# A change to a kernel

A Trainium2 kernel in raw Bass for eight cores. Each change is traced through the code before it is run; then its result is given, and at the end why.

## The inputs

From the reference program:

~~~python
D_MODEL = 1024
BATCH = 8
SEQ = 2048
DEPTH = 2
GRID_W = 64
CTX_LEN = 256
EPS = 1e-6
A_HEADS = 4
A_HEAD_DIM = 64
A_WIDTH = 2 * A_HEADS * A_HEAD_DIM
ROPE_THETA = 10000.0
ATTN_Q_BLOCK = 128
B_HEADS = 4
B_KEY_DIM = 128
B_VAL_DIM = 128
B_KEY_TOT = B_HEADS * B_KEY_DIM
B_WIDTH = B_HEADS * B_VAL_DIM
HGRN_CHUNK = 64
C_GROUPS = 4
C_GROUP_DIM = 128
C_WIDTH = C_GROUPS * C_GROUP_DIM
C_CHUNK = 128
D_WIDTH = 512
CONV_W = 3
EVEN_SPLITS = (A_WIDTH, A_WIDTH, A_WIDTH, A_WIDTH, B_KEY_TOT, B_WIDTH, B_KEY_TOT, B_KEY_TOT, B_WIDTH)
ODD_SPLITS = (C_WIDTH, C_WIDTH, C_WIDTH, D_WIDTH, D_WIDTH, D_WIDTH, D_WIDTH)
EVEN_IN = sum(EVEN_SPLITS)
ODD_IN = sum(ODD_SPLITS)
N_EVEN = (DEPTH + 1) // 2
N_ODD = DEPTH // 2
def setup_inputs(seed: int = 0) -> dict:
    key = jax.random.key(seed)
    ks = jax.random.split(key, 20)
    nrm = lambda k, shape, s: jax.random.normal(k, shape, jnp.float32) * s
    return {
        "x": nrm(ks[0], (BATCH, SEQ, D_MODEL), 1.0),
        "c": nrm(ks[1], (BATCH, D_MODEL), 1.0),
        "ctx": nrm(ks[2], (BATCH, CTX_LEN, D_MODEL), 1.0),
        "c_ctx": nrm(ks[3], (D_MODEL,), 1.0),
        "norm_gain": 1.0 + nrm(ks[4], (DEPTH, D_MODEL), 0.02),
        "ada_w": nrm(ks[5], (DEPTH, D_MODEL, 3 * D_MODEL), D_MODEL ** -0.5),
        "ada_b": nrm(ks[6], (DEPTH, 3 * D_MODEL), 0.02),
        "even_w_in": nrm(ks[7], (N_EVEN, D_MODEL, EVEN_IN), D_MODEL ** -0.5),
        "even_w_out": nrm(ks[8], (N_EVEN, A_WIDTH + B_WIDTH, D_MODEL), (A_WIDTH + B_WIDTH) ** -0.5),
        "attn_qk_gain": 1.0 + nrm(ks[9], (N_EVEN, 2, A_HEAD_DIM), 0.02),
        "attn_lambda": nrm(ks[10], (N_EVEN, 4, A_HEAD_DIM), 0.1),
        "attn_subln_gain": 1.0 + nrm(ks[11], (N_EVEN, 2 * A_HEAD_DIM), 0.02),
        "hgrn_lb_logits": nrm(ks[12], (2, N_EVEN + 1, B_KEY_TOT), 0.5),
        "hgrn_norm_gain": 1.0 + nrm(ks[13], (N_EVEN, B_VAL_DIM), 0.02),
        "odd_w_in": nrm(ks[14], (N_ODD, D_MODEL, ODD_IN), D_MODEL ** -0.5),
        "odd_w_out": nrm(ks[15], (N_ODD, C_WIDTH + D_WIDTH, D_MODEL), (C_WIDTH + D_WIDTH) ** -0.5),
        "gmlp_v_gain": 1.0 + nrm(ks[16], (N_ODD, C_WIDTH), 0.02),
        "gmlp_w_s": nrm(ks[17], (N_ODD, C_GROUPS, C_CHUNK, C_CHUNK), C_CHUNK ** -0.5),
        "gmlp_b_s": 1.0 + nrm(ks[18], (N_ODD, C_GROUPS, C_CHUNK), 0.02),
        "conv_w": nrm(ks[19], (N_ODD, CONV_W, D_WIDTH), CONV_W ** -0.5),
    }
~~~

## The kernel

This version passes the check below. Parts that the changes do not touch are left out, as marked.

~~~python
import numpy as np
import concourse.bass as bass
import concourse.mybir as mybir
from concourse.bass_utils import run_bass_kernel_spmd
from concourse.alu_op_type import AluOpType as ALU
F32 = mybir.dt.float32
BF16 = mybir.dt.bfloat16
AF = mybir.ActivationFunctionType
AX = mybir.AxisListType
D = 1024
SEQ = 2048
CTX = 256
NT = SEQ + CTX
EPS = 1e-6
LAM_INIT = 0.8 - 0.6 * 1.0
ENGINES = ("pe", "act", "dve", "pool", "sp")
class Waits:
    def __init__(self, engine):
        self.engine = engine
        self.reached = {}
    def wait_ge(self, sem, value):
        if value > self.reached.get(sem.name, 0):
            self.reached[sem.name] = value
            self.engine.wait_ge(sem, value)
    def at(self, instruction, sem, value):
        if value > self.reached.get(sem.name, 0):
            self.reached[sem.name] = value
            instruction._wait_ge(sem, value)
        return instruction
class Use:
    def __init__(self, bank, full, before, after):
        self.bank = bank
        self.full = full
        self.before = before
        self.after = after
# ... lines 36 to 38 left out
        self.through = [0] * 8
        self.turn = 0
    def take(self, bank, readers=1):
        before = self.through[bank]
# ... lines 43 to 46 left out
        bank = banks[self.turn % len(banks)]
# ... lines 48 to 52 left out
        self.top = 0
# ... lines 54 to 62 left out
    def f32(self, *shape):
        n = int(np.prod(shape))
        off = self.top
        self.top += n
        assert self.top <= self.n, ("arena overflow", self.top, self.n)
        return self.view(self.ap[:, off:off + n], shape)
    def bf16(self, *shape):
        n = int(np.prod(shape))
        nw = (n + 1) // 2
        off = self.top
        self.top += nw
        assert self.top <= self.n, ("arena overflow", self.top, self.n)
        return self.view(self.ap[:, off:off + nw].bitcast(BF16)[:, 0:n], shape)
# ... lines 76 to 78 left out
    engine, w = k.eng[e], k.w[e]
# ... lines 80 to 84 left out
ADA_FIRST = (2, 3, 0, 1)
ADA_LATER = ((0, 4), (0, 5), (1, 0), (1, 1), (1, 2), (1, 3), (1, 4), (1, 5))
def load_ada(k, out, l, n, sem):
    k.pool.dma_start(out=out, in_=k.adaw_d[l].rearrange("(k p) n -> p k n", p=128)[:, :, n * 512:(n + 1) * 512]).then_inc(sem, 16)
# ... lines 89 to 95 stand in the diff
            sp.dma_start(out=k.cs, in_=k.cs_d).then_inc(s["adab"], 16)
def pool_ada(k):
    pool, s = k.pool, k.s
    for i, n in enumerate(ADA_FIRST):
        load_ada(k, k.wada[i], 0, n, s["wada%d" % i])
    for g in (1, 2, 0, 3):
        pool.dma_start(out=k.wA[g], in_=k.ewA_d.rearrange("(k p) n -> p k n", p=128)[:, :, g * 512:(g + 1) * 512]).then_inc(s["wA%d" % g], 16)
    pool.memset(k.mh, -0.5)
    pool.memset(k.vaug[:, :, :, 128:130], 1.0)
def act_ada(k):
# ... lines 106 to 122 stand in the diff
    w.wait_ge(s["adab"], 32)
    for p in range(2):
        for half in range(2):
            to, of = slice(32 * half, 32 * half + 32), slice(64 * p + 32 * (1 - half), 64 * p + 32 * (1 - half) + 32)
            g_to = k.gqk[:, 64 * p + 32 * half:64 * p + 32 * half + 32].unsqueeze(1).to_broadcast([128, 16, 32])
            g_of = k.gqk[:, of].unsqueeze(1).to_broadcast([128, 16, 32])
            dve.tensor_tensor(out=k.tabC[:, :, p, to], in0=k.cs[:, :, 0:32], in1=g_to, op=ALU.mult)
            dve.scalar_tensor_tensor(out=k.tabS[:, :, p, to], in0=k.cs[:, :, 32:64], scalar=1.0 if half else -1.0, in1=g_of, op0=ALU.mult, op1=ALU.mult).then_inc(s["tab"], 1)
    dve.tensor_scalar(out=k.gS, in0=k.gS, scalar1=1.0 - LAM_INIT, scalar2=None, op0=ALU.mult)
    dve.tensor_tensor(out=k.lamb[:, 0:64], in0=k.lamb[:, 0:64], in1=k.lamb[:, 64:128], op=ALU.mult)
    dve.tensor_tensor(out=k.lamb[:, 128:192], in0=k.lamb[:, 128:192], in1=k.lamb[:, 192:256], op=ALU.mult).then_inc(s["lam"], 1)
# ... lines 134 to 164 stand in the diff
def with_q(t):
    return max(0, t - 1)
def qss_before(t):
    return 2 * t + max(0, t - 2)
def act_square_x(k, t):
    act, w, s = k.act, k.w["act"], k.s
    w.wait_ge(s["nsq"], t)
    sq = act.activation(out=k.junk, in_=k.xt[t % 3], func=AF.Square, accum_out=k.ssx[:, t:t + 1])
    w.at(sq, s["xt%d" % (t % 3)], 16 * (t // 3 + 1))
    sq.then_inc(s["nsq"], 1)
def sp_proj(k):
    sp, w, s = k.sp, k.w["sp"], k.s
# ... lines 177 to 187 stand in the diff
            w.wait_ge(s["hT"], t)
            w.wait_ge(s["xb"], t + 1)
            for c in range(8):
                mm = pe.transpose(out=pt[:, c, :], in_=k.xb[t % 2][:, c * 128:(c + 1) * 128], identity=k.identB)
            mm.then_inc(s["tr"], 1)
        if 0 <= step - 1 < N_TOK:
            t = step - 1
            lhs = k.hT[:, :, t * 128:(t + 1) * 128]
            b = 2 * (t % 2)
            w.wait_ge(s["hT"], t + 1)
            w.wait_ge(s["qk_read"], t - 1)
# ... lines 199 to 205 left out
            mm.then_inc(s["qk"], 1)
            w.wait_ge(s["wA2"], 16)
            w.wait_ge(s["v_out"], t)
# ... lines 209 to 211 left out
            if t >= 2:
                w.wait_ge(s["wA3"], 16)
                w.wait_ge(s["g_out"], t - 2)
# ... lines 215 to 231 stand in the diff
            ev.then_inc(s["hT"], 1)
        if step + 2 < N_TOK:
            act_square_x(k, step + 2)
        if 0 <= step - 1 < N_TOK:
            t = step - 1
            b, lo = 2 * (t % 2), 0 if t >= 2 else 512
            w.wait_ge(s["qss"], qss_before(t - 1) + 1 if t else 0)
            sq = act.activation(out=k.sq[:, lo:1024], in_=k.psum[:, b:b + 2, :].rearrange("p b n -> p (b n)")[:, lo:1024], func=AF.Square)
            w.at(sq, s["qk"], t + 1)
            sq.then_inc(s["sqk"], 1)
            ev = act.copy(out=k.vaug[:, t, :, 0:128], in_=k.bank(4).rearrange("p (h n) -> p h n", n=128))
            w.at(ev, s["v"], t + 1)
            ev.then_inc(s["v_out"], 1)
            if t >= 2:
# ... lines 246 to 261 stand in the diff
            w.wait_ge(s["qk_read"], t + 1)
            w.wait_ge(s["rope_add"], with_q(t))
            w.wait_ge(s["qss"], qss_before(t + 1))
            w.wait_ge(s["qktr"], t - 1)
            f = dve.tensor_tensor(out=k.qkb[t % 2][:, 64 * lo:1024].rearrange("p (g n) -> p g n", n=64), in0=k.qc[t % 2][:, 64 * lo:1024].rearrange("p (g n) -> p g n", n=64),
# ... lines 267 to 305 stand in the diff
        if 0 <= step + 1 < N_TOK:
            t = step + 1
            r = 1 if t < 2 else 0
            w.wait_ge(s["tr"], t - 1)
            w.wait_ge(s["nmod"], t + 1)
            pool.tensor_tensor(out=k.xb[t % 2], in0=k.xt[t % 3], in1=k.bc[r][:, 0:D], op=ALU.add).then_inc(s["xb"], 1)
        if step + 2 < N_TOK:
            t = step + 2
            w.wait_ge(s["nsq"], t + 1)
            pool.tensor_scalar(out=k.ssx[:, t:t + 1], in0=k.ssx[:, t:t + 1], scalar1=1.0 / D, scalar2=EPS, op0=ALU.mult, op1=ALU.add).then_inc(s["nrs"], 1)
            w.wait_ge(s["nrs"], 2 * t + 1)
            pool.tensor_tensor(out=k.rsx[:, t:t + 1], in0=k.ssx[:, t:t + 1], in1=k.mh[:, 0:1], op=ALU.pow).then_inc(s["nrs"], 1)
# ... lines 318 to 329 stand in the diff
def acc_bank(m, t):
    return (m * 4 + t) // 3
def acc_of(k, m, t):
    c = ((m * 4 + t) % 3) * 130
    return k.psum[:, acc_bank(m, t), c:c + 130]
# ... lines 335 to 338 left out
def sp_attn(k):
    sp, w, s = k.sp, k.w["sp"], k.s
    w.wait_ge(s["qkT"], N_TOK)
    sp.dma_start(out=k.grow2[0:1, :], in_=k.ng_d[1:2, :]).then_inc(s["grow2"], 16)
    for n, (l, c) in enumerate(ADA_LATER):
        w.wait_ge(s["row2"], later_rows(n - 1))
        sp.dma_start(out=k.bias2[n % 2][0:1, :], in_=k.adab_d[l:l + 1, c * 512:(c + 1) * 512]).then_inc(s["bias%d" % (n % 2)], 16)
        if n >= 1:
            w.wait_ge(s["row2"], later_rows(n))
            sp.dma_start(out=k.mods_d[0:1, (n - 1) * 512:n * 512], in_=k.row2[(n - 1) % 2][0:1, :]).then_inc(s["mods%d" % ((n - 1) % 2)], 16)
    w.wait_ge(s["row2"], later_rows(8))
    sp.dma_start(out=k.mods_d[0:1, 7 * 512:8 * 512], in_=k.row2[1][0:1, :]).then_inc(s["mods1"], 16)
    for p in range(2):
        w.wait_ge(s["mods%d" % p], 64)
    sp.dma_start(out=k.gate_bc[0], in_=k.mods_d[0, 0:D].partition_broadcast(128)).then_inc(s["gate_bc"], 16)
# ... lines 354 to 359 stand in the diff
        mm = pe.matmul(k.bank(3 + 2 * (g % 2) + m), lhsT=k.qkT[rows, 4 + b // 4, j * 128:(j + 1) * 128], rhs=k.qkT[rows, b // 4, q0:q0 + 512], start=True, stop=True)
        w.at(mm, s["exp"], g - 1)
    mm.then_inc(s["score"], 1)
def pe_yt(k, b):
    pe, w, s = k.pe, k.w["pe"], k.s
    pyt = k.bank_bf(7)[:, 0:512].rearrange("p (t c) -> p t c", c=128)
    n = later_chunk(b + 1)
    if n is not None:
        w.wait_ge(s["row2"], later_rows(n + 1))
    w.wait_ge(s["yT"], b)
    w.wait_ge(s["ep_y"], 5 * (b + 1))
    for t in range(4):
        mm = pe.transpose(out=pyt[:, t, :], in_=k.ep_y[:, (b % 2) * 4 + t, :], identity=k.identB)
# ... lines 373 to 385 stand in the diff
                first = (m * 4 + t) % 3 == 0
                if j == 0 and b > 0 and (m, t) == (1, 2):
                    pe_score(k, g + 3)
                mm = pe.matmul(acc_of(k, m, t)[:, 0:129], lhsT=k.Et[g % 3][:, m * 512 + t * 128:m * 512 + (t + 1) * 128], rhs=k.vaug[:, j, b // 4, 0:129],
                               start=(j == 0 and first), stop=(j == N_KEYS - 1), skip_group_check=True)
                if j == 0 and first and b > 0:
                    w.at(mm, s["acc"], 3 * (b - 1) + acc_bank(m, t) + 1)
        mm.then_inc(s["pv"], 1)
        n = later_chunk(b)
        if n is not None and j < 8:
# ... lines 396 to 398 left out
            mm = pe.matmul(k.bank(7)[0:1, :], lhsT=k.csT[:, j, 0:1], rhs=k.wa2[n % 2][:, j, :], start=(j == 0), stop=(j == 7))
            if j == 7:
                mm.then_inc(s["ada_mm"], 1)
        if b > 0 and j == 13:
            pe_yt(k, b - 1)
def act_attn(k):
    act, w, s = k.act, k.w["act"], k.s
    w.wait_ge(s["lam"], 2)
    act.activation(out=k.lamt[:, 2:4], in_=k.lamt[:, 0:2], func=AF.Exp).then_inc(s["lam_exp"], 1)
    for g in range(N_UNITS):
        w.wait_ge(s["pv"], g - 2)
# ... lines 410 to 415 stand in the diff
    dve.scalar_tensor_tensor(out=k.lamt[:, 4:5], in0=k.lamt[:, 3:4], scalar=-LAM_INIT, in1=k.lamt[:, 2:3], op0=ALU.add, op1=ALU.subtract).then_inc(s["lam"], 1)
    for b in range(N_BLOCKS):
        h, i = divmod(b, 4)
        acc = k.accS.rearrange("p (a c) -> p a c", c=130)
        w.wait_ge(s["pv"], N_KEYS * (b + 1))
        for bank, n in ((0, 390), (1, 390), (2, 260)):
# ... lines 422 to 424 left out
        dve.reciprocal(out=es[:, 0:8].unsqueeze(2), in_=acc[:, :, 128:129]).then_inc(s["ep"], 1)
# ... lines 426 to 433 left out
        for t in range(4):
            sl = (b % 2) * 4 + t
            w.wait_ge(s["ep"], 19 * b + 3 + t)
            dve.scalar_tensor_tensor(out=k.ep_f[:, 2 * sl + 1, :], in0=acc[:, t, 0:128], scalar=es[:, t:t + 1], in1=k.ep_f[:, 2 * sl, :], op0=ALU.mult, op1=ALU.add).then_inc(s["ep"], 1)
# ... lines 438 to 443 left out
        dve.tensor_scalar(out=es[:, 8:12], in0=es[:, 8:12], scalar1=1.0 / 128, scalar2=EPS, op0=ALU.mult, op1=ALU.add).then_inc(s["ep"], 1)
# ... lines 445 to 447 left out
            dve.scalar_tensor_tensor(out=k.ep_f[:, 2 * sl, :], in0=k.ep_f[:, 2 * sl + 1, :], scalar=es[:, 12 + t:13 + t], in1=k.gS, op0=ALU.mult, op1=ALU.mult).then_inc(s["ep"], 1)
        n = later_chunk(b + 1)
        if n is not None:
# ... lines 451 to 457 stand in the diff
                w.wait_ge(s["grow2"], 16)
                w.wait_ge(s["row2"], later_rows(n) + 1)
                add = dve.scalar_tensor_tensor(out=row, in0=row, scalar=1.0, in1=k.grow2[0:1, (c - 2) * 512:(c - 1) * 512], op0=ALU.add, op1=ALU.mult)
            add.then_inc(s["row2"], 1)
        w.wait_ge(s["ytr"], b + 1)
        dve.tensor_copy(out=k.yT[:, h, i * 512:(i + 1) * 512], in_=k.bank_bf(7)[:, 0:512]).then_inc(s["yT"], 1)
def pool_attn(k):
    pool, w, s = k.pool, k.w["pool"], k.s
    w.wait_ge(s["qkT"], N_TOK)
    for n in range(2):
        load_ada(k, k.wa2[n], ADA_LATER[n][0], ADA_LATER[n][1], s["wa2%d" % n])
    load_wvg(k)
# ... lines 470 to 476 stand in the diff
        pool.tensor_tensor(out=es[:, 12:16], in0=es[:, 8:12], in1=k.mh[:, 0:4], op=ALU.pow).then_inc(s["ep_y"], 1)
        w.wait_ge(s["ytr"], b - 1)
        for t in range(4):
# ... lines 480 to 543 left out
class HgrnUses:
# ... lines 545 to 548 left out
    def step(self, what, a, i):
# ... lines 550 to 578 left out
def sp_hgrn_consts(k):
    sp, w, s = k.sp, k.w["sp"], k.s
    w.wait_ge(s["score"], 8 * N_KEYS)
    for d in range(2):
        for e in range(2):
            sp.dma_start(out=k.lbl[:, d, e, :], in_=k.lbl_d[d, e].rearrange("(h p) -> p h", p=128), allow_slow_non_contiguous=True).then_inc(s["lbl"], 16)
    sp.dma_start(out=k.tri, in_=k.tri_d).then_inc(s["bconst"], 16)
    sp.dma_start(out=k.smask, in_=k.smask_d).then_inc(s["bconst"], 16)
    sp.dma_start(out=k.hgT, in_=k.hg_d.rearrange("(p o) -> p o", o=1), allow_slow_non_contiguous=True).then_inc(s["bconst"], 16)
def pe_hgrn(k):
# ... lines 589 to 592 left out
    for what, a, i in hgrn_order():
# ... lines 594 to 651 left out
        elif what == "U":
# ... lines 653 to 659 left out
            for d in range(2):
                c0 = block_tokens(pair_blocks(p)[d])[0] // 64
                for n, c in enumerate(group_chunks(i, d)):
                    half = c % 2
                    rows = slice(64 * half, 64 * half + 64)
# ... lines 665 to 693 left out
def act_hgrn(k):
# ... lines 695 to 699 left out
    for what, a, i in hgrn_order():
# ... lines 701 to 703 left out
        if what == "v":
            u = of["v", 0, i]
            w.wait_ge(s["full%d" % u.bank], u.full)
            act.copy(out=k.vtok[:, i, :], in_=k.bank(u.bank)).then_inc(s["free%d" % u.bank], 1)
# ... lines 708 to 711 left out
        elif what == "T":
# ... lines 713 to 719 left out
            act.copy(out=kt[:, :, 0:nt // 128, :], in_=pk[:, :, 0:nt // 128, :]).then_inc(s["free%d" % u.bank], 1)
# ... lines 721 to 745 left out
        elif what == "E":
            w.wait_ge(s["marg"], a + 1)
            for d in range(2):
                b = pair_blocks(p)[d]
                c0 = block_tokens(b)[0] // 64
                lo, hi = (0, nt // 64) if p else ((1, 4) if d == 0 else (0, 3))
# ... lines 752 to 754 left out
                act.activation(out=k.m[d][:, c0 + lo:c0 + hi], in_=k.marg[par][:, d, lo:hi], func=AF.Exp).then_inc(s["m"], 1)
# ... lines 756 to 762 left out
        elif what == "q":
            for d in range(2):
# ... lines 765 to 768 left out
                act.copy(out=k.qf[:, (b - 1) * 512:b * 512], in_=k.bank(u.bank)).then_inc(s["free%d" % u.bank], 1)
# ... lines 770 to 782 left out
def dve_hgrn(k):
# ... lines 784 to 790 left out
    dve.tensor_scalar(out=k.lbv[:, 0, :, :], in0=k.lbv[:, 0, :, :], scalar1=1.0, scalar2=None, op0=ALU.add).then_inc(s["lb_add"], 1)
# ... lines 792 to 795 left out
    dve.tensor_scalar(out=k.lbv[:, 2, :, :], in0=k.lbv[:, 0, :, :], scalar1=-1.0, scalar2=None, op0=ALU.add).then_inc(s["lbv"], 1)
    w.wait_ge(s["lbv"], 1)
    for what, a, i in hgrn_order():
# ... lines 799 to 803 left out
        if what == "mid":
# ... lines 805 to 816 left out
            dve.tensor_tensor(out=k.lall[:, 0:nch].unsqueeze(2), in0=G3[1][:, :, 63:64], in1=lfb[:, :, 63:64], op=ALU.add).then_inc(s["mid1"], 1)
            w.wait_ge(s["mid1"], a + 1)
            lo = 0 if p else 1
            dve.tensor_tensor(out=marg[:, 0, lo:nch].unsqueeze(2), in0=G3[0][:, lo:nch, 31:32], in1=k.lstb[0][:, cf + lo - 1:cf + nch - 1].unsqueeze(2), op=ALU.add)
            dve.tensor_tensor(out=k.lall[:, 8:8 + nch].unsqueeze(2), in0=k.lall[:, 0:nch].unsqueeze(2), in1=G3[1][:, :, 31:32], op=ALU.subtract).then_inc(s["mid2"], 1)
# ... lines 822 to 958 left out
def sp_wo0(k):
    sp, w, s = k.sp, k.w["sp"], k.s
# ... lines 961 to 964 left out
        sp.dma_start(out=k.o_stg[c % 3], in_=k.ewout_d[c * 128:(c + 1) * 128, :]).then_inc(s["wos%d" % (c % 3)], 16)
def sp_tail(k):
    sp, w, s = k.sp, k.w["sp"], k.s
# ... lines 968 to 973 left out
        sp.dma_start(out=k.o_xt[t], in_=k.x_d[t * 128:(t + 1) * 128, :]).then_inc(s["oxt%d" % t], 16)
    sp.dma_start(out=k.gate_bc[1], in_=k.mods_d[0, 3 * D:4 * D].partition_broadcast(128)).then_inc(s["gate_bc"], 16)
    sp.dma_start(out=k.bc1, in_=k.mods_d[0, D:3 * D].partition_broadcast(128)).then_inc(s["bc1"], 16)
    sp.dma_start(out=k.wsF, in_=k.ws_d.rearrange("g t s -> t g s")).then_inc(s["cconst"], 16)
    sp.dma_start(out=k.bsT, in_=k.bs_d.rearrange("g t -> t g"), allow_slow_non_contiguous=True).then_inc(s["cconst"], 16)
    sp.dma_start(out=k.vgS, in_=k.vg_d.partition_broadcast(128)).then_inc(s["cconst"], 16)
    for t in range(3):
        sp.dma_start(out=k.cwT[:, :, t], in_=k.cw_d[t].rearrange("(j p) -> p j", p=128), allow_slow_non_contiguous=True).then_inc(s["cw"], 16)
    for t in range(N_TILES):
        for u in us.o[t]:
            w.wait_ge(s["free%d" % u.bank], u.after)
        if t + 2 < N_TILES:
            sp.dma_start(out=k.o_xt[t % 2], in_=k.x_d[(t + 2) * 128:(t + 3) * 128, :]).then_inc(s["oxt%d" % (t % 2)], 16)
        sp.dma_start(out=k.out_d[t * 128:(t + 1) * 128, :], in_=k.xnew[t % 3]).then_inc(s["xst%d" % (t % 3)], 16)
    for c in range(8):
# ... lines 989 to 992 left out
        sp.dma_start(out=k.o_stg[c % 3], in_=k.owout_d[c * 128:(c + 1) * 128, :]).then_inc(s["wos%d" % (c % 3)], 16)
# ... lines 994 to 996 left out
    for i in range(4):
        sp.dma_start(out=k.xr[i], in_=k.out_d[i * 128:(i + 1) * 128, :]).then_inc(s["xr%d" % i], 16)
    for i in range(N_TILES):
        for u in uc.out[i]:
            w.wait_ge(s["free%d" % u.bank], u.after)
        sp.dma_start(out=k.out_d[i * 128:(i + 1) * 128, :], in_=k.xr[i % 4]).then_inc(s["store%d" % (i % 4)], 16)
        if i >= 1 and i + 3 < N_TILES:
            w.wait_ge(s["store%d" % ((i - 1) % 4)], 16 * ((i - 1) // 4 + 1))
            sp.dma_start(out=k.xr[(i - 1) % 4], in_=k.out_d[(i + 3) * 128:(i + 4) * 128, :]).then_inc(s["xr%d" % ((i - 1) % 4)], 16)
    for p in range(4):
        w.wait_ge(s["store%d" % p], 64)
def pe_tail(k):
# ... lines 1009 to 1011 left out
    for t in range(N_TILES + 3):
# ... lines 1013 to 1055 left out
        if 0 <= t - 1 < N_TILES:
            i, u = t - 1, us.t[t - 1]
            pt = k.bank_bf(u.bank).rearrange("p (j c) -> p j c", c=128)
# ... lines 1059 to 1063 left out
def act_tail(k):
# ... lines 1065 to 1067 left out
    for t in range(N_TILES + 3):
        if 0 <= t - 2 < N_TILES:
            i, u = t - 2, us.t[t - 2]
            pt = k.bank_bf(u.bank).rearrange("p (j c) -> p j c", c=128)
            ev = act.copy(out=k.h1[:, :, i * 128:(i + 1) * 128], in_=pt)
            w.at(ev, s["full%d" % u.bank], u.full)
            ev.then_inc(s["free%d" % u.bank], 1)
        if t < N_TILES:
            w.wait_ge(s["free%d" % us.o[t][0].bank], us.o[t][0].after)
            sq = act.activation(out=k.xm[t % 2], in_=k.xnew[t % 3], func=AF.Square, accum_out=k.t_stat[:, 0, t:t + 1])
            w.at(sq, s["free%d" % us.o[t][1].bank], us.o[t][1].after)
            sq.then_inc(s["t_sum"], 1)
        if 0 <= t - 2 < N_TILES:
# ... lines 1081 to 1084 left out
            ev = act.activation(out=k.c_gu[p], in_=k.bank(us.u[i].bank), func=AF.Gelu)
            w.at(ev, s["full%d" % us.u[i].bank], us.u[i].full)
            ev.then_inc(s["free%d" % us.u[i].bank], 1)
            w.wait_ge(s["c_vn"], i - 1)
            ev = act.activation(out=k.c_gv[p], in_=k.bank(us.v[i].bank), func=AF.Gelu)
            w.at(ev, s["full%d" % us.v[i].bank], us.v[i].full)
            ev.then_inc(s["free%d" % us.v[i].bank], 1)
            w.wait_ge(s["c_u"], i - 1)
            ev = act.activation(out=k.c_sg[p], in_=k.bank(us.g[i].bank), func=AF.Tanh, scale=0.5)
            w.at(ev, s["full%d" % us.g[i].bank], us.g[i].full)
            ev.then_inc(s["free%d" % us.g[i].bank], 1)
        if 0 <= t - 3:
            i, u = t - 3, us.y[t - 3]
            ev = act.copy(out=k.yT[:, 0:4, i * 128:(i + 1) * 128], in_=k.bank_bf(u.bank)[:, 0:512].rearrange("p (g c) -> p g c", c=128))
            w.at(ev, s["full%d" % u.bank], u.full)
            ev.then_inc(s["free%d" % u.bank], 1)
def dve_tail(k):
    dve, w, s = k.dve, k.w["dve"], k.s
    us = TailUses(k.bk["dve"])
    for t in range(N_TILES + 3):
        if t < N_TILES:
            for n in range(2):
# ... lines 1107 to 1112 left out
                dve.tensor_tensor(out=k.xnew[t % 3][:, n * 512:(n + 1) * 512], in0=k.bank(u.bank), in1=k.o_xt[t % 2][:, n * 512:(n + 1) * 512], op=ALU.add).then_inc(s["free%d" % u.bank], 1)
# ... lines 1114 to 1116 left out
        if 0 <= t - 3:
# ... lines 1118 to 1123 left out
            for g in range(4):
                ev = dve.scalar_tensor_tensor(out=k.c_y[i % 2][:, g * 128:(g + 1) * 128], in0=ps[:, g, :], scalar=k.bsT[:, g:g + 1], in1=k.c_gu[i % 2][:, g * 128:(g + 1) * 128], op0=ALU.add, op1=ALU.mult)
            ev.then_inc(s["free%d" % u.bank], 1)
# ... lines 1127 to 1131 left out
        if 0 <= t - 2 < N_TILES:
# ... lines 1133 to 1140 left out
            dve.tensor_scalar(out=k.c_st[:, i, 1:2], in0=k.c_st[:, i, 0:1], scalar1=1.0 / 512, scalar2=EPS, op0=ALU.mult, op1=ALU.add).then_inc(s["c_ms"], 1)
            w.wait_ge(s["free%d" % u.bank], u.after - 1)
            dve.scalar_tensor_tensor(out=sg, in0=sg, scalar=1.0, in1=k.bank(u.bank), op0=ALU.add, op1=ALU.mult).then_inc(s["free%d" % u.bank], 1)
            w.wait_ge(s["c_rs"], i + 1)
            dve.scalar_tensor_tensor(out=k.c_vn[i % 2], in0=gv, scalar=k.c_st[:, i, 2:3], in1=k.vgS, op0=ALU.mult, op1=ALU.mult).then_inc(s["c_vn"], 1)
def pool_tail(k):
# ... lines 1147 to 1152 left out
    for t in range(N_TILES + 2):
        if t < N_TILES:
            w.wait_ge(s["t_sum"], t + 1)
            pool.tensor_scalar(out=k.t_stat[:, 1, t:t + 1], in0=k.t_stat[:, 0, t:t + 1], scalar1=1.0 / D, scalar2=EPS, op0=ALU.mult, op1=ALU.add).then_inc(s["t_ms"], 1)
            w.wait_ge(s["t_ms"], t + 1)
            pool.tensor_tensor(out=k.t_stat[:, 2, t:t + 1], in0=k.t_stat[:, 1, t:t + 1], in1=k.mhalf, op=ALU.pow).then_inc(s["t_rstd"], 1)
# ... lines 1159 to 1161 left out
            pool.tensor_tensor(out=k.xm[t % 2], in0=k.xs[t % 2], in1=k.bc1[:, 0:D], op=ALU.add).then_inc(s["xm"], 1)
# ... lines 1163 to 1166 left out
        if 0 <= t - 2:
            i = t - 2
            w.wait_ge(s["c_ms"], i + 1)
            pool.tensor_tensor(out=k.c_st[:, i, 2:3], in0=k.c_st[:, i, 1:2], in1=k.mhalf, op=ALU.pow).then_inc(s["c_rs"], 1)
# ... lines 1171 to 1208 left out
def act_conv(k):
# ... lines 1210 to 1212 left out
    for n in range(17):
        if n < 16:
# ... lines 1215 to 1217 left out
            ev = act.copy(out=k.d_csb[n % 2], in_=k.bank(u.bank))
            w.at(ev, s["full%d" % u.bank], u.full)
            ev.then_inc(s["free%d" % u.bank], 1)
# ... lines 1221 to 1225 left out
        if n < 16:
# ... lines 1227 to 1229 left out
            ev = act.activation(out=k.d_sgd[n % 2], in_=k.bank(u.bank), func=AF.Silu)
            w.at(ev, s["full%d" % u.bank], u.full)
            ev.then_inc(s["free%d" % u.bank], 1)
def dve_conv(k):
# ... lines 1234 to 1236 left out
    for n in range(17):
# ... lines 1238 to 1244 left out
        if n >= 1:
            m = n - 1
            w.wait_ge(s["conv0"], m + 1)
            dve.scalar_tensor_tensor(out=k.cvt[m % 4], in0=zcols(k, m, 1), scalar=k.cwT[:, m // 4, 1:2], in1=k.cvt[m % 4], op0=ALU.mult, op1=ALU.add).then_inc(s["conv1"], 1)
# ... lines 1249 to 1254 left out
        if n >= 1:
# ... lines 1256 to 1258 left out
            dve.scalar_tensor_tensor(out=k.cvt[m % 4], in0=zcols(k, m, 2), scalar=k.cwT[:, m // 4, 2:3], in1=k.cvt[m % 4], op0=ALU.mult, op1=ALU.add).then_inc(s["conv2"], 1)
# ... lines 1260 to 1264 left out
    for i in range(N_TILES):
        for n in range(2):
# ... lines 1267 to 1270 left out
            dve.tensor_tensor(out=xr, in0=k.bank(u.bank), in1=xr, op=ALU.add).then_inc(s["free%d" % u.bank], 1)
# ... lines 1272 to 1292 left out
def lay_out(k, nc):
    NW = (nc.sbuf_bytes_remaining - 2048) // 4
    AR = Arena(nc.alloc_sbuf_tensor("arena", [128, NW], F32).ap())
    k.hT = AR.bf16(8, NT)
# ... lines 1297 to 1299 left out
    k.identF, k.cvT, k.gqk, k.lamb, k.gS = AR.f32(128), AR.f32(8, 2), AR.f32(128), AR.f32(256), AR.f32(128)
    PACK = AR.top - PK
    AR.top = PK
    k.pack = AR.f32(PACK)
    k.identB = AR.bf16(128)
# ... lines 1305 to 1307 left out
    AR.top = GB + D
    k.lbl, k.tri, k.smask, k.hgT = AR.f32(2, 2, 4), AR.f32(2, 128), AR.f32(512), AR.f32(1)
    assert AR.top <= P_TOP
    AR.top = P_TOP
    k.wA = [AR.bf16(8, 512) for _ in range(4)]
    QK = AR.top
    k.qkT = AR.bf16(8, NT)
    k.vaug = AR.bf16(18, 4, 130)
    GA = AR.top
    k.gateA = AR.bf16(16, 512)
    k.lamt, k.mh = AR.f32(8), AR.f32(16)
    k.csT = AR.bf16(8, 2)
    T = AR.top
    k.ssx, k.rsx = AR.f32(18), AR.f32(18)
    k.qss, k.qrs = [AR.f32(16) for _ in range(2)], [AR.f32(16) for _ in range(2)]
    T1 = AR.top
# ... lines 1324 to 1334 stand in the diff
    AR.top = GB
    k.bc[0] = AR.f32(2 * D)
    AR.top = GA + 2 * D
    k.bc[1] = AR.f32(2 * D)
    AR.top = YT
    k.tabC, k.tabS = AR.f32(16, 2, 64), AR.f32(16, 2, 64)
# ... lines 1341 to 1351 stand in the diff
    AR.top = P_TOP
    k.Smid = [AR.bf16(32, 128) for _ in range(2)]
    AR.top = P_TOP
# ... lines 1355 to 1377 left out
    AR.top = 0
# ... lines 1379 to 1381 left out
    AR.top = 0
    wD23 = [AR.bf16(4, 8, 128) for _ in range(2)]
    AR.top = P_TOP
# ... lines 1385 to 1390 left out
    AR.top = XT
    k.wD = [wD0, AR.bf16(4, 8, 128)] + wD23
    AR.top = WB
    k.o_wo = [AR.bf16(D) for _ in range(6)]
    Z = AR.top
    AR.top = HG_TOP
    k.o_wo += [AR.bf16(D) for _ in range(2)]
    AR.top = Z
# ... lines 1399 to 1415 left out
    AR.top = Z
# ... lines 1417 to 1453 left out
def sp_program(k):
# ... lines 1455 to 1458 left out
    stage_end(k, "sp")
    sp_wo0(k)
    sp_tail(k)
def build(debug=False):
    nc = bass.Bass("TRN2", target_bir_lowering=False)
    k = Kernel()
    def din(name, shape, dt=F32):
        return nc.dram_tensor(name, list(shape), dt, kind="ExternalInput").ap()
# ... lines 1467 to 1473 stand in the diff
    k.ewA_d = din("even_w_A", [D, 2048])
    k.ewB_d = din("even_w_B", [4, 128, 3 * 8 * 128])
    k.ewV_d = din("even_w_V", [128, 8 * 512])
    k.ewG_d = din("even_w_G", [128, 8 * 512])
    k.ewout_d = din("even_w_out", [D, D])
    k.lbl_d = din("lb_logits", [2, 2, 512])
    k.hg_d = din("hgrn_g", [128])
    k.owC_d = din("odd_w_C", [128, 3 * 8 * 512])
    k.owD_d = din("odd_w_D", [4, 128, 4 * 8 * 128])
    k.owout_d = din("odd_w_out", [D, D])
# ... lines 1484 to 1493 left out
    k.psum = nc.alloc_psum_tensor("psum", [128, 8, 512], F32).ap()
    k.bank = lambda i: k.psum[:, i, :]
    k.bank_bf = lambda i: k.psum[:, i, :].bitcast(BF16)
    k.s = Semaphores(nc)
    k.pe, k.act, k.dve, k.pool, k.sp = nc.tensor, nc.scalar, nc.vector, nc.gpsimd, nc.sync
# ... lines 1499 to 1507 left out
def _consts():
# ... lines 1509 to 1512 left out
    rows = SEQ // 64
    row = np.repeat(np.arange(rows, dtype=f32), 64)
# ... lines 1515 to 1527 left out
    _CONST.update(identF=ident, cos_sin=np.ascontiguousarray(cos_sin), tri=tri, smask=smask)
    return _CONST
def make_in_maps(x, c, ctx, c_ctx, norm_gain, ada_w, ada_b, even_w_in, even_w_out, attn_qk_gain,
                 attn_lambda, attn_subln_gain, hgrn_lb_logits, hgrn_norm_gain, odd_w_in, odd_w_out,
                 gmlp_v_gain, gmlp_w_s, gmlp_b_s, conv_w):
    f = lambda a: np.ascontiguousarray(np.asarray(a, dtype=np.float32))
    ewin = f(even_w_in)[0]
    rows = lambda a: f(a.reshape(8, 128, -1).transpose(1, 0, 2).reshape(128, -1))
    ewB = f(np.stack([np.concatenate([rows(ewin[:, g * 512 + h * 128:g * 512 + (h + 1) * 128]) for g in (4, 6, 7)], axis=1) for h in range(4)]))
    owin = f(odd_w_in)[0]
    owC = f(np.concatenate([rows(owin[:, g * 512:(g + 1) * 512]) for g in range(3)], axis=1))
# ... lines 1539 to 1545 stand in the diff
    ident = const.pop("identF")
    shared.update(const)
    vecs = np.tile(np.concatenate([f(attn_qk_gain)[0].reshape(128), f(attn_lambda)[0].reshape(256), f(attn_subln_gain)[0]])[None], (128, 1))
    x = f(x)
# ... lines 1550 to 1566 left out
~~~

## The check

Each version is built for the chip and then run in the instruction-level simulator with its race detector on. The run must end, and the outputs must be finite and agree with the reference within bounds. A version can fail by a data race, a semaphore race, a deadlock, NaN or inf, wrong values, a read of memory that it has not written, or a refusal by the build. The simulator fills memory that was never written with NaN and refuses most reads of bytes that still belong to an earlier tile.

## Change 1, to the kernel above

~~~diff
--- before.py
+++ after.py
@@ -89,7 +89,7 @@
 def sp_ada(k):
     sp, w, s = k.sp, k.w["sp"], k.s
     sp.dma_start(out=k.pack, in_=k.pack_d).then_inc(s["consts"], 16)
-    sp.dma_start(out=k.adab[0:2, :], in_=k.rows_d).then_inc(s["adab"], 16)
+    sp.dma_start(out=k.adab, in_=k.rows_d.partition_broadcast(128)).then_inc(s["adab"], 16)
     for t in range(3):
         sp.dma_start(out=k.xt[t], in_=norm_source(k, t)).then_inc(s["xt%d" % t], 16)
         if t == 0:
@@ -106,17 +106,15 @@
     act, w, s = k.act, k.w["act"], k.s
     w.wait_ge(s["consts"], 16)
     act.activation(out=k.csT, in_=k.cvT, func=AF.Silu).then_inc(s["csT"], 1)
-    for i, n in enumerate(ADA_FIRST):
-        if i < 2:
-            act_square_x(k, i)
-        w.wait_ge(s["bc_mm"], 2 * i + 1)
-        act.copy(out=k.bc[1][:, n * 512:(n + 1) * 512], in_=k.bank(4 + (2 * i) % 4)).then_inc(s["bc_ctx"], 1)
+    for t in range(2):
+        act_square_x(k, t)
 def dve_ada(k):
     dve, w, s = k.dve, k.w["dve"], k.s
     w.wait_ge(s["consts"], 16)
     dve.tensor_copy(out=k.identB, in_=k.identF)
+    w.wait_ge(s["csT"], 1)
     for r in range(2):
-        cp = dve.tensor_copy(out=k.sel[0:2, r, :], in_=k.identF[0:2, r:r + 1].to_broadcast([2, 128]))
+        cp = dve.tensor_copy(out=k.csB[:, r, :, :], in_=k.csT[:, :, r:r + 1].to_broadcast([128, 8, 128]))
     cp.then_inc(s["tab"], 1)
     dve.tensor_scalar(out=k.gqk[:, 0:64], in0=k.gqk[:, 0:64], scalar1=0.125, scalar2=None, op0=ALU.mult).then_inc(s["tab"], 1)
     w.wait_ge(s["tab"], 2)
@@ -134,31 +132,29 @@
     w.wait_ge(s["lam"], 1)
     dve.tensor_reduce(out=k.lamt[:, 0:1], in_=k.lamb[:, 0:64], op=ALU.add, axis=AX.X)
     dve.tensor_reduce(out=k.lamt[:, 1:2], in_=k.lamb[:, 128:192], op=ALU.add, axis=AX.X).then_inc(s["lam"], 1)
+    dve.tensor_scalar(out=k.adab[:, D:2 * D], in0=k.adab[:, D:2 * D], scalar1=1.0, scalar2=None, op0=ALU.add).then_inc(s["row"], 1)
+    w.wait_ge(s["row"], 1)
     for i, n in enumerate(ADA_FIRST):
-        row = k.Rrow[0:2, n * 512:(n + 1) * 512]
-        w.wait_ge(s["ada_mm"], i + 1)
-        add = dve.tensor_tensor(out=row, in0=k.bank(i)[0:2, :], in1=k.adab[0:2, n * 512:(n + 1) * 512], op=ALU.add)
-        if n >= 2:
-            add.then_inc(s["row"], 1)
-            w.wait_ge(s["row"], 2 * i + 1)
-            add = dve.scalar_tensor_tensor(out=row, in0=row, scalar=1.0, in1=k.adab[0:2, n * 512 + D:(n + 1) * 512 + D], op0=ALU.add, op1=ALU.mult)
-        add.then_inc(s["row"], 1)
-        w.wait_ge(s["bc_mm"], 2 * i + 2)
-        dve.tensor_copy(out=k.bc[0][:, n * 512:(n + 1) * 512], in_=k.bank(4 + (2 * i + 1) % 4)).then_inc(s["bc_x"], 1)
+        cols = slice(n * 512, (n + 1) * 512)
+        for r in (1, 0):
+            m = 2 * i + 1 - r
+            w.wait_ge(s["ada_mm"], m + 1)
+            add = dve.tensor_tensor(out=k.bc[r][:, cols], in0=k.bank(m), in1=k.adab[:, cols], op=ALU.add)
+            if n < 2:
+                add.then_inc(s["bc"], 1)
+            else:
+                add.then_inc(s["row"], 1)
+                w.wait_ge(s["row"], m + 2)
+                dve.tensor_tensor(out=k.bc[r][:, cols], in0=k.bc[r][:, cols], in1=k.adab[:, D + n * 512:D + (n + 1) * 512], op=ALU.mult).then_inc(s["bc"], 1)
 def pe_ada(k):
     pe, w, s = k.pe, k.w["pe"], k.s
-    w.wait_ge(s["csT"], 1)
+    w.wait_ge(s["tab"], 1)
     for i, n in enumerate(ADA_FIRST):
         w.wait_ge(s["wada%d" % i], 16)
-        for c in range(8):
-            mm = pe.matmul(k.bank(i)[0:2, :], lhsT=k.csT[:, c, :], rhs=k.wada[i][:, c, :], start=(c == 0), stop=(c == 7))
-        mm.then_inc(s["ada_mm"], 1)
-        w.wait_ge(s["tab"], 1)
-        w.wait_ge(s["row"], (2, 4, 5, 6)[i])
         for r in (1, 0):
-            m = 2 * i + (1 - r)
-            w.wait_ge(s["bc_ctx" if r else "bc_x"], i - 1)
-            pe.matmul(k.bank(4 + m % 4), lhsT=k.sel[0:2, r, :], rhs=k.Rrow[0:2, n * 512:(n + 1) * 512], start=True, stop=True).then_inc(s["bc_mm"], 1)
+            for c in range(8):
+                mm = pe.matmul(k.bank(2 * i + 1 - r), lhsT=k.csB[:, r, c, :], rhs=k.wada[i][:, c, :], start=(c == 0), stop=(c == 7))
+            mm.then_inc(s["ada_mm"], 1)
 N_TOK = 18
 def norm_source(k, t):
     return k.ctx_d[t * 128:(t + 1) * 128, :] if t < 2 else k.x_d[(t - 2) * 128:(t - 1) * 128, :]
@@ -177,11 +173,24 @@
     for t in range(3, N_TOK):
         w.wait_ge(s["xb"], t - 2)
         sp.dma_start(out=k.xt[t % 3], in_=norm_source(k, t)).then_inc(s["xt%d" % (t % 3)], 16)
+def pe_qk_transpose(k, t):
+    pe, w, s = k.pe, k.w["pe"], k.s
+    pt = k.bank_bf(7).rearrange("p (c n) -> p c n", n=128)
+    w.wait_ge(s["qkT"], t)
+    w.wait_ge(s["qkb"], t + 1)
+    for c in range(0 if t >= 2 else 4, 8):
+        mm = pe.transpose(out=pt[:, c, :], in_=k.qkb[t % 2][:, c * 128:(c + 1) * 128], identity=k.identB)
+    mm.then_inc(s["qktr"], 1)
+def act_qk_out(k, t):
+    act, w, s = k.act, k.w["act"], k.s
+    lo = 0 if t >= 2 else 4
+    ev = act.copy(out=k.qkT[:, lo:8, t * 128:(t + 1) * 128], in_=k.bank_bf(7).rearrange("p (c n) -> p c n", n=128)[:, lo:8, :])
+    w.at(ev, s["qktr"], t + 1)
+    ev.then_inc(s["qkT"], 1)
 def pe_proj(k):
     pe, w, s = k.pe, k.w["pe"], k.s
-    w.wait_ge(s["bc_ctx"], 4)
-    w.wait_ge(s["bc_x"], 4)
-    for step in range(N_TOK + 2):
+    w.wait_ge(s["bc"], 8)
+    for step in range(N_TOK + 1):
         if step < N_TOK:
             t = step
             pt = k.bank_bf(6).rearrange("p (c n) -> p c n", n=128)
@@ -215,17 +224,11 @@
                 for c in range(8):
                     mm = pe.matmul(k.bank(5), lhsT=lhs[:, c, :], rhs=k.wA[3][:, c, :], start=(c == 0), stop=(c == 7))
                 mm.then_inc(s["g"], 1)
-        if 0 <= step - 2:
-            t = step - 2
-            pt = k.bank_bf(7).rearrange("p (c n) -> p c n", n=128)
-            w.wait_ge(s["qkT"], t)
-            w.wait_ge(s["qkb"], t + 1)
-            for c in range(0 if t >= 2 else 4, 8):
-                mm = pe.transpose(out=pt[:, c, :], in_=k.qkb[t % 2][:, c * 128:(c + 1) * 128], identity=k.identB)
-            mm.then_inc(s["qktr"], 1)
+        if 0 <= step - 3:
+            pe_qk_transpose(k, step - 3)
 def act_proj(k):
     act, w, s = k.act, k.w["act"], k.s
-    for step in range(N_TOK + 2):
+    for step in range(N_TOK + 1):
         if step < N_TOK:
             ev = act.copy(out=k.hT[:, :, step * 128:(step + 1) * 128], in_=k.bank_bf(6).rearrange("p (c n) -> p c n", n=128))
             w.at(ev, s["tr"], step + 1)
@@ -246,16 +249,45 @@
                 ev = act.activation(out=k.gateA[:, t - 2, :], in_=k.bank(5), func=AF.Silu)
                 w.at(ev, s["g"], t - 1)
                 ev.then_inc(s["g_out"], 1)
-        if 0 <= step - 2:
-            t = step - 2
-            lo = 0 if t >= 2 else 4
-            ev = act.copy(out=k.qkT[:, lo:8, t * 128:(t + 1) * 128], in_=k.bank_bf(7).rearrange("p (c n) -> p c n", n=128)[:, lo:8, :])
-            w.at(ev, s["qktr"], t + 1)
-            ev.then_inc(s["qkT"], 1)
+        if 0 <= step - 3:
+            act_qk_out(k, step - 3)
 def dve_proj(k):
     dve, w, s = k.dve, k.w["dve"], k.s
     w.wait_ge(s["tab"], 6)
     for step in range(-1, N_TOK + 2):
+        if step + 1 < N_TOK:
+            t = step + 1
+            r = 1 if t < 2 else 0
+            w.wait_ge(s["bc"], 8)
+            m = dve.scalar_tensor_tensor(out=k.xt[t % 3], in0=k.xt[t % 3], scalar=k.rsx[:, t:t + 1], in1=k.bc[r][:, D:2 * D], op0=ALU.mult, op1=ALU.mult)
+            w.at(m, s["nrs"], 2 * t + 2)
+            m.then_inc(s["nmod"], 1)
+        if 0 <= step - 1 < N_TOK:
+            t = step - 1
+            b, lo = 2 * (t % 2), 0 if t >= 2 else 8
+            pq = k.psum[:, b:b + 2, :].rearrange("p b (g n) -> p b g n", n=64)
+            c4 = k.qc[t % 2].rearrange("p (b g n) -> p b g n", b=2, n=64)
+            d4 = k.qd.rearrange("p (b g n) -> p b g n", b=2, n=64)
+            w.wait_ge(s["qkb"], t - 1)
+            red = dve.tensor_reduce(out=k.qss[t % 2][:, lo:16], in_=k.sq[:, 64 * lo:1024].rearrange("p (g n) -> p g n", n=64), op=ALU.add, axis=AX.X)
+            w.at(red, s["sqk"], t + 1)
+            red.then_inc(s["qss"], 1)
+            if t >= 2:
+                for p in range(2):
+                    dve.tensor_tensor(out=c4[:, p], in0=pq[:, p], in1=k.tabC[:, t - 2, p, :].unsqueeze(1).to_broadcast([128, 8, 64]), op=ALU.mult)
+            w.wait_ge(s["qss"], qss_before(t) + 1)
+            dve.tensor_scalar(out=k.qss[t % 2][:, lo:16], in0=k.qss[t % 2][:, lo:16], scalar1=1.0 / 64, scalar2=EPS, op0=ALU.mult, op1=ALU.add).then_inc(s["qss"], 1)
+            if t < 2:
+                dve.tensor_tensor(out=c4[:, 1], in0=pq[:, 1], in1=k.gqk[:, 64:128].unsqueeze(1).to_broadcast([128, 8, 64]), op=ALU.mult).then_inc(s["qk_read"], 1)
+            else:
+                w.wait_ge(s["rope_add"], with_q(t) - 1)
+                for p in range(2):
+                    for half in range(2):
+                        d = dve.tensor_tensor(out=d4[:, p, :, 32 * half:32 * half + 32], in0=pq[:, p, :, 32 - 32 * half:64 - 32 * half],
+                                              in1=k.tabS[:, t - 2, p, 32 * half:32 * half + 32].unsqueeze(1).to_broadcast([128, 8, 32]), op=ALU.mult)
+                d.then_inc(s["qk_read"], 1)
+                w.wait_ge(s["qk_read"], t + 1)
+                dve.tensor_tensor(out=k.qc[t % 2][:, 512:1024], in0=k.qc[t % 2][:, 512:1024], in1=k.qd[:, 512:1024], op=ALU.add).then_inc(s["qss"], 1)
         if 0 <= step - 2:
             t = step - 2
             lo = 0 if t >= 2 else 8
@@ -267,39 +299,6 @@
                                   in1=k.qrs[t % 2][:, lo:16].unsqueeze(2).to_broadcast([128, 16 - lo, 64]), op=ALU.mult)
             w.at(f, s["qrs"], t + 1)
             f.then_inc(s["qkb"], 1)
-        if step + 1 < N_TOK:
-            t = step + 1
-            r = 1 if t < 2 else 0
-            w.wait_ge(s["bc_ctx" if r else "bc_x"], 4)
-            m = dve.scalar_tensor_tensor(out=k.xt[t % 3], in0=k.xt[t % 3], scalar=k.rsx[:, t:t + 1], in1=k.bc[r][:, D:2 * D], op0=ALU.mult, op1=ALU.mult)
-            w.at(m, s["nrs"], 2 * t + 2)
-            m.then_inc(s["nmod"], 1)
-        if 0 <= step - 1 < N_TOK:
-            t = step - 1
-            b, lo = 2 * (t % 2), 0 if t >= 2 else 8
-            red = dve.tensor_reduce(out=k.qss[t % 2][:, lo:16], in_=k.sq[:, 64 * lo:1024].rearrange("p (g n) -> p g n", n=64), op=ALU.add, axis=AX.X)
-            w.at(red, s["sqk"], t + 1)
-            red.then_inc(s["qss"], 1)
-            w.wait_ge(s["qkb"], t - 1)
-            pq = k.psum[:, b:b + 2, :].rearrange("p b (g n) -> p b g n", n=64)
-            c4 = k.qc[t % 2].rearrange("p (b g n) -> p b g n", b=2, n=64)
-            if t < 2:
-                dve.tensor_tensor(out=c4[:, 1], in0=pq[:, 1], in1=k.gqk[:, 64:128].unsqueeze(1).to_broadcast([128, 8, 64]), op=ALU.mult).then_inc(s["qk_read"], 1)
-            else:
-                d4 = k.qd.rearrange("p (b g n) -> p b g n", b=2, n=64)
-                for p in range(2):
-                    dve.tensor_tensor(out=c4[:, p], in0=pq[:, p], in1=k.tabC[:, t - 2, p, :].unsqueeze(1).to_broadcast([128, 8, 64]), op=ALU.mult)
-                w.wait_ge(s["rope_add"], with_q(t) - 1)
-                for p in range(2):
-                    for half in range(2):
-                        d = dve.tensor_tensor(out=d4[:, p, :, 32 * half:32 * half + 32], in0=pq[:, p, :, 32 - 32 * half:64 - 32 * half],
-                                              in1=k.tabS[:, t - 2, p, 32 * half:32 * half + 32].unsqueeze(1).to_broadcast([128, 8, 32]), op=ALU.mult)
-                d.then_inc(s["qk_read"], 1)
-            w.wait_ge(s["qss"], qss_before(t) + 1)
-            dve.tensor_scalar(out=k.qss[t % 2][:, lo:16], in0=k.qss[t % 2][:, lo:16], scalar1=1.0 / 64, scalar2=EPS, op0=ALU.mult, op1=ALU.add).then_inc(s["qss"], 1)
-            if t >= 2:
-                w.wait_ge(s["qk_read"], t + 1)
-                dve.tensor_tensor(out=k.qc[t % 2][:, 512:1024], in0=k.qc[t % 2][:, 512:1024], in1=k.qd[:, 512:1024], op=ALU.add).then_inc(s["qss"], 1)
 def pool_proj(k):
     pool, w, s = k.pool, k.w["pool"], k.s
     for step in range(-2, N_TOK + 1):
@@ -318,12 +317,12 @@
         if 0 <= step - 1 < N_TOK:
             t = step - 1
             lo = 0 if t >= 2 else 8
+            w.wait_ge(s["qss"], qss_before(t) + 2)
+            w.wait_ge(s["qkb"], t - 1)
+            pool.tensor_tensor(out=k.qrs[t % 2][:, lo:16], in0=k.qss[t % 2][:, lo:16], in1=k.mh[:, lo:16], op=ALU.pow).then_inc(s["qrs"], 1)
             if t >= 2:
                 w.wait_ge(s["qk_read"], t + 1)
                 pool.tensor_tensor(out=k.qc[t % 2][:, 0:512], in0=k.qc[t % 2][:, 0:512], in1=k.qd[:, 0:512], op=ALU.add).then_inc(s["rope_add"], 1)
-            w.wait_ge(s["qss"], qss_before(t) + 2)
-            w.wait_ge(s["qkb"], t - 1)
-            pool.tensor_tensor(out=k.qrs[t % 2][:, lo:16], in0=k.qss[t % 2][:, lo:16], in1=k.mh[:, lo:16], op=ALU.pow).then_inc(s["qrs"], 1)
 N_BLOCKS = 16
 N_KEYS = 18
 N_UNITS = N_BLOCKS * N_KEYS
@@ -354,6 +353,7 @@
 def pe_score(k, g):
     pe, w, s = k.pe, k.w["pe"], k.s
     b, j = divmod(g, N_KEYS)
+    w.wait_ge(s["qkT"], max(j + 1, 6) if b == 0 else N_TOK)
     q0 = CTX + (b % 4) * 512
     for m in range(2):
         rows = slice(64 * m, 64 * m + 64)
@@ -373,13 +373,19 @@
     mm.then_inc(s["ytr"], 1)
 def pe_attn(k):
     pe, w, s = k.pe, k.w["pe"], k.s
-    w.wait_ge(s["qkT"], N_TOK)
+    w.wait_ge(s["v_out"], N_TOK)
+    w.wait_ge(s["g_out"], N_TOK - 2)
+    w.wait_ge(s["hT"], N_TOK)
+    w.wait_ge(s["qk_read"], N_TOK)
     for g in range(2):
         pe_score(k, g)
+    pe_qk_transpose(k, N_TOK - 2)
     for g in range(N_UNITS):
         b, j = divmod(g, N_KEYS)
         if g + 2 < N_UNITS and (j != 1 or b == 0):
             pe_score(k, g + 2)
+        if g == 9:
+            pe_qk_transpose(k, N_TOK - 1)
         w.wait_ge(s["exp"], g + 1)
         for m in range(2):
             for t in range(4):
@@ -410,6 +416,10 @@
         e = act.activation(out=k.Et[g % 3], in_=k.psum[:, 3 + 2 * (g % 2):5 + 2 * (g % 2), :].rearrange("p b n -> p (b n)"), func=AF.Exp)
         w.at(e, s["score"], g + 1)
         e.then_inc(s["exp"], 1)
+        if g == 1:
+            act_qk_out(k, N_TOK - 2)
+        if g == 10:
+            act_qk_out(k, N_TOK - 1)
 def dve_attn(k):
     dve, w, s = k.dve, k.w["dve"], k.s
     w.wait_ge(s["lam_exp"], 1)
@@ -451,7 +461,7 @@
             row, (l, c) = k.row2[n % 2][0:1, :], ADA_LATER[n]
             w.wait_ge(s["bias%d" % (n % 2)], 16 * (n // 2 + 1))
             w.wait_ge(s["mods%d" % (n % 2)], 16 * (n // 2))
-            w.wait_ge(s["ada_mm"], 5 + n)
+            w.wait_ge(s["ada_mm"], 9 + n)
             add = dve.tensor_tensor(out=row, in0=k.bank(7)[0:1, :], in1=k.bias2[n % 2][0:1, :], op=ALU.add)
             if l == 1 and c in (2, 3):
                 add.then_inc(s["row2"], 1)
@@ -470,7 +480,7 @@
     for b in range(N_BLOCKS):
         n = later_chunk(b)
         if n is not None and n + 2 < len(ADA_LATER):
-            w.wait_ge(s["ada_mm"], 5 + n)
+            w.wait_ge(s["ada_mm"], 9 + n)
             load_ada(k, k.wa2[n % 2], ADA_LATER[n + 2][0], ADA_LATER[n + 2][1], s["wa2%d" % (n % 2)])
         es = k.ep_s[b % 2]
         w.wait_ge(s["ep"], 19 * b + 15)
@@ -1324,11 +1334,8 @@
     k.sq, k.qc, k.qd = AR.f32(1024), [AR.f32(1024) for _ in range(2)], AR.f32(1024)
     assert AR.top == T1 + 4 * D
     k.qkb, k.junk = [AR.bf16(1024) for _ in range(2)], AR.bf16(1024)
-    k.sel = AR.f32(2, 128)
     AR.top = T1
-    k.adab, k.cs = AR.f32(3 * D), AR.f32(16, 64)
-    AR.top = GA
-    k.Rrow = AR.f32(2 * D)
+    k.adab, k.cs, k.csB = AR.f32(3 * D), AR.f32(16, 64), AR.bf16(2, 8, 128)
     AR.top = QK
     k.wada = [AR.bf16(8, 512) for _ in range(4)]
     k.bc = [None, None]
@@ -1341,11 +1348,11 @@
     k.xt, k.xb = [AR.f32(D) for _ in range(3)], [AR.bf16(D) for _ in range(2)]
     assert AR.top <= YT + 4 * SEQ
     AR.top = T
-    k.Et = [AR.bf16(1024) for _ in range(3)]
+    k.bias2, k.row2 = [AR.f32(512) for _ in range(2)], [AR.f32(512) for _ in range(2)]
     k.accS, k.ep_f, k.ep_y = AR.f32(8 * 130), AR.f32(16, 128), AR.bf16(8, 128)
     k.ep_s = [AR.f32(16) for _ in range(2)]
     AR.top = YT + 2 * SEQ
-    k.grow2, k.bias2, k.row2 = AR.f32(D), [AR.f32(512) for _ in range(2)], [AR.f32(512) for _ in range(2)]
+    k.Et, k.grow2 = [AR.bf16(1024) for _ in range(3)], AR.f32(D)
     AR.top = P_TOP + 4 * D
     k.wa2 = [AR.bf16(8, 512) for _ in range(2)]
     assert AR.top <= QK
@@ -1467,7 +1474,7 @@
     k.x_d = din("x", [SEQ, D])
     k.ctx_d = din("ctx", [CTX, D])
     k.pack_d = din("pack", [128, 656])
-    k.rows_d = din("rows", [2, 3 * D])
+    k.rows_d = din("rows", [3 * D])
     k.ng_d = din("norm_gain", [2, D])
     k.adaw_d = din("ada_w", [2, D, 3 * D])
     k.adab_d = din("ada_b", [2, 3 * D])
@@ -1539,7 +1546,7 @@
     owD = f(np.stack([np.concatenate([rows(owin[:, 1536 + g * 512 + j * 128:1536 + g * 512 + (j + 1) * 128]) for g in range(4)], axis=1) for j in range(4)]))
     shared = dict(
         norm_gain=f(norm_gain), ada_w=f(ada_w), ada_b=f(ada_b), even_w_A=f(ewin[:, 0:2048]), even_w_B=ewB, even_w_V=rows(ewin[:, 2560:3072]), even_w_G=rows(ewin[:, 4096:4608]), even_w_out=f(even_w_out)[0],
-        rows=f(np.tile(np.concatenate([f(ada_b)[0, 0:2 * D], f(norm_gain)[0]])[None], (2, 1))),
+        rows=np.concatenate([f(ada_b)[0, 0:2 * D], f(norm_gain)[0]]),
         lb_logits=f(hgrn_lb_logits), hgrn_g=f(hgrn_norm_gain)[0], odd_w_C=owC, odd_w_D=owD, odd_w_out=f(odd_w_out)[0],
         v_gain=f(gmlp_v_gain)[0], w_s=f(gmlp_w_s)[0], b_s=f(gmlp_b_s)[0], conv_w=f(conv_w)[0])
     const = dict(_consts())
~~~

### Trace

1. The hunks in order.
   - sp_ada: `adab` is filled on 128 partitions.
   - act_ada: the `bc[1]` copies go; two `act_square_x` calls stay.
   - dve_ada: `csB` replaces `sel`; `bc[r]` is formed straight from banks 0-7; semaphores `row`, `bc`.
   - pe_ada: 64 matmuls, `ada_mm` reaches 8.
   - pe_proj/act_proj: the q/k transpose lags three steps; tiles 16 and 17 move into attention (bank 7, `qktr`, `qkT`).
   - dve_proj/pool_proj: reordered.
   - pe_score/pe_attn/act_attn: new waits and two late transposes.
   - `ada_mm` waits become 9 + n.
   - lay_out: `csB` added, `Rrow` and `sel` gone, `Et` exchanged with `bias2`/`row2`.
   - `rows_d` is `[3 * D]`.

2. Host and load. `rows` concatenates 2048 and 1024 floats, matching `din("rows", [3 * D])`; `partition_broadcast(128)` gives [128, 3072], the size of `k.adab`. `adab` and `cs` share one semaphore, but dve waits for 32, the full count of both. The Trainium skill's DMA page says only the full count shows that data has landed. Closed.

3. Who writes `csB` before PE reads it? DVE waits `csT` 1, then copies `csT[:, :, r:r+1]` ([128,8,1]) to [128,8,128] for r = 0, 1; the second copy increments `tab` to 1. PE waits `tab` 1, and DVE is a FIFO, so r = 0 precedes. Each `lhsT` is bf16 [128,128] and the output is [128,512], one bank.

4. Counts in ada. The `+1` raises `row` to 1, waited on. For n=2: m=0 raises `row` to 2 and waits m+2=2; m=1 gives 3; n=3 gives 4 and 5. For n=0, 1 only `bc` rises. `bc` totals four multiplies plus four adds = 8. Values: (bank + b + 1) times `adab[:, D + n*512]`, which for n=2 starts at 2048, the gain. This equals the old formula. Bank m = 2i+1-r runs 0..7, each written once, and DVE reads m after `ada_mm` m+1, so no bank meets two engines. The first bank 6 transpose follows `bc` 8.

5. `csB` space, offsets from T1 in words: `adab` 0-3072, `cs` 3072-4096, `csB` 4096-5120 (2*8*128/2 = 1024). `junk` starts at 4096+1024 = 5120, and ACT writes `junk` during ada: adjacent, not overlapping. `qkb` lies on `csB`, but its first write by DVE follows `ada_mm` 8. `sq` lies on `adab`; ACT writes it after `qk`, which follows `bc` 8.

6. dve_proj at a middle step, 10: nmod for tile 11, block B for tile 9, then f for tile 8. B(9) waits `qkb` 8, that is f(7), issued in step 9. The reduce into `qss[1]` follows f(7), which waited for `qrs` 8, so Pool's read of `qss[1]` is finished. `qss` increments keep the order reduce, scale, add, so `qss_before` still counts 2 per tile below 2 and 3 after. B(9)'s `qd` write waits `rope_add` 7 (tiles 2-8), and its wait on `qss` 25+1 covers DVE's own add for tile 8.

7. Can Pool and DVE now wait on each other? Pool step 10 takes pow(9) with `qss` scale of tile 9 and `qkb` 8, both reached in DVE's step 10 or earlier, then add(9) with `qk_read` 10. DVE's B(10) in step 11 waits add(9); f(9) comes after that and needs `qrs` 10 and `rope_add` 8. Nothing in Pool step 10 needs f(8). Its `xb` for tile 11 needs nmod(11), the first item of DVE's step. No cycle.

8. Transpose lag: PE step 10 transposes tile 7, needing `qkb` 8 from DVE step 9. f(8) needs `qktr` 7, given at PE step 9. At the end PE's step 18 handles tile 15 (`qktr` 16), which is what f(17) awaits. ACT's matching copies also end at tile 15, so `qkT` is 16 on leaving.

9. Attention entry. Score 0 writes banks 3, 4 and score 1 banks 5, 6. Bank 3 was last read for tile 17: `qk_read` 18 covers DVE, and DVE waited for `sqk` 18, covering ACT. `v_out` 18, `g_out` 16 and `hT` 18 cover banks 4, 5, 6. For b=0 the queries are columns 256-767, tiles 2-5, so `max(j + 1, 6)` suffices; key tile j needs j+1.

10. Late tiles. PE issues transpose 16 after two scores; it waits `qkT` 16 and `qkb` 17. ACT copies it after exp 1. Transpose 17 at g=9 waits `qkT` 17. ACT copies it after exp 10, which needs score 10, issued by PE in iteration 8. Score 16, in iteration 14, needs `qkT` 17; score 17, in iteration 15, needs 18. No loop forms. Does an `ada_mm` matmul reach bank 7 meanwhile? `later_chunk` is left out, but DVE only consumes `later_chunk(b + 1)` with b from 0; from b=1 the scores already wait for 18, closing the copy before bank 7 is rewritten. A chunk in block 0 would have no consumer.

11. `ada_mm` now starts at 8, so chunk n is 9+n; both waits match.

12. Moved buffers, words from T: `bias2` 0-1024, `row2` 1024-2048, `accS` 2048-3088, `ep_f` 3088-5136, `ep_y` to 5648, `ep_s` to 5680, below the projection's 5732. The live leftovers are `qkb` at 4196-5220. `ep_f` is written by DVE after `pv` 18; PE's MATMULs complete in order, and transpose 17 precedes that. `bias2` loads wait `qkT` 18, after every use of `sq`, `qss`, `qrs`.

13. `Et` sits at YT+4096, 1536 words, on `xt[0]` and half of `xt[1]`; `grow2` follows to 2560. Pool's last `xt` read precedes `xb` 18, awaited by PE before the scores, awaited by exp. `yT` heads 0-3 end at YT+4096 exactly.

14. Which later writers now meet `row2` and `Et`? The hgrn placements are left out. SP waits `mods` 64 before issuing `lbl`, so anything after `lbl` is ordered behind the last `row2` read; others cannot be checked.

15. No fault is found in the printed lines. The riskiest new access is the late write of `qkT` tiles 16-17 through bank 7 beside running scores; `w.wait_ge(s["qkT"], max(j + 1, 6) if b == 0 else N_TOK)` closes it. What remains is the unseen reuse of T and YT after attention. The forecast is a pass.

Verdict before the run: it passes the check (chance of passing: 79 in 100).

### Result

The version passed the check. It also gave the right result on a Trainium2 chip.

## Why change 1 passed

A near version failed with a data race:

~~~text
PsumBankConflict: PSUM bank conflict (core 0): DVE READ(psum) and the earlier Activation READ(psum) both use PSUM bank 0, partitions 0-31, and nothing orders them: the earlier instruction is Activation instruction #16 and engine DVE is only synchronized with Activation instructions through #12.
Prior Instruction I-7962 : ACT Activation wait:S[qk]>=3 out=[dt.float32@arena_set+46492:[[52703, 128], [1, 1024]]] in=[dt.float32@psum_set:[[4096, 128], [1, 1024]], 0, 1, 0] func=ActivationFunctionType.Square  update:S[sqk]++1
[cut]
~~~

From that version to this one (the hunks that bear on the fault; one other is left out):

~~~diff
--- before.py
+++ after.py
@@ -270,11 +270,10 @@
             d4 = k.qd.rearrange("p (b g n) -> p b g n", b=2, n=64)
             w.wait_ge(s["qkb"], t - 1)
-            w.wait_ge(s["qk"], t + 1)
+            red = dve.tensor_reduce(out=k.qss[t % 2][:, lo:16], in_=k.sq[:, 64 * lo:1024].rearrange("p (g n) -> p g n", n=64), op=ALU.add, axis=AX.X)
+            w.at(red, s["sqk"], t + 1)
+            red.then_inc(s["qss"], 1)
             if t >= 2:
                 for p in range(2):
                     dve.tensor_tensor(out=c4[:, p], in0=pq[:, p], in1=k.tabC[:, t - 2, p, :].unsqueeze(1).to_broadcast([128, 8, 64]), op=ALU.mult)
-            red = dve.tensor_reduce(out=k.qss[t % 2][:, lo:16], in_=k.sq[:, 64 * lo:1024].rearrange("p (g n) -> p g n", n=64), op=ALU.add, axis=AX.X)
-            w.at(red, s["sqk"], t + 1)
-            red.then_inc(s["qss"], 1)
             w.wait_ge(s["qss"], qss_before(t) + 1)
             dve.tensor_scalar(out=k.qss[t % 2][:, lo:16], in0=k.qss[t % 2][:, lo:16], scalar1=1.0 / 64, scalar2=EPS, op0=ALU.mult, op1=ALU.add).then_inc(s["qss"], 1)
~~~

The delicate place is the reordered block in `dve_proj`. DVE's `tabC` multiply reads `pq`, PSUM banks `b` and `b + 1`, and ACT's Square reads the same banks to fill `k.sq`. Both are reads, yet the Trainium skill's PSUM page counts two engines on one bank × quadrant as a collision, reads against reads included.

What keeps them apart is that the `tensor_reduce` stands first with `w.at(red, s["sqk"], t + 1)`. `sqk` rises when the Square completes, and the wait rides on an instruction ahead of the multiplies in DVE's FIFO queue, so they start after ACT has left the bank.

The near version put the reduce after the multiplies, and before them, beside the `qkb` wait for an older tile, only `w.wait_ge(s["qk"], t + 1)`. `qk` is PE's count: it shows that the matmuls are done, not the Square. The message names this pair: an ACT Square waiting on `S[qk]>=3` that updates `sqk`, and a DVE read of bank 0. `qk` 3 is tile 2, the first with `t >= 2`, and `b = 2 * (t % 2)` is 0 there. Tiles 0 and 1 skip the multiplies, and their own PSUM read follows the reduce in both versions.

One further differing hunk is left out above; the printed hunk alone accounts for the message.

The trace in hindsight. The forecast was right, but the deciding pair was not tested. Step 6 ran the new `dve_proj` order only for `qss`, `qd` and `qrs`; it never set DVE's bank reads against ACT's Square on the same banks. Step 9 touched the pair only for the hand-over ("DVE waited for `sqk` 18").

Step 15 put the most risk on the late write of `qkT` tiles 16-17. The near version failed elsewhere, at the `tabC` read of `pq`, held here by `w.at(red, s["sqk"], t + 1)`. That read is not new: the kernel before the change already kept it behind the same reduce, so step 15 is not shown false, but the moved block deserved the same check.

The counts in steps 4, 5, 11 and 12 recount correctly. Steps 10 and 14 rested on left-out lines, `later_chunk` and the hgrn placements; the pass settles both for the simulator, and the chip result was right too.

To carry over. When PSUM reads are moved earlier on one engine, check that a wait ahead of them covers the other engine's reads of the same bank, not only the matmul that filled it.
